# A change to a kernel

A Trainium2 kernel in raw Bass for eight cores. Each change is traced through the code before it is run; then its result is given, and at the end why.

## The inputs

From the reference program:

~~~python
D_MODEL = 1024
BATCH = 8
SEQ = 2048
DEPTH = 4
HEAD_DIM = 64
CONV_WIDTH = 3 * D_MODEL // 8
POOL_WIDTH = D_MODEL // 4
SGU_WIDTH = D_MODEL - CONV_WIDTH - POOL_WIDTH
CONV_HEADS = CONV_WIDTH // HEAD_DIM
SGU_HEADS = SGU_WIDTH // HEAD_DIM
POOL_WINDOWS = (2, 4, 8, 16)
POOL_GROUPS = len(POOL_WINDOWS)
POOL_GROUP_DIM = POOL_WIDTH // POOL_GROUPS
CONV_K = 3
CHUNK = 128
MIX_WIDTH = CONV_WIDTH + POOL_WIDTH + SGU_WIDTH
IN_WIDTH = 3 * CONV_WIDTH + POOL_WIDTH + 2 * SGU_WIDTH
D_FF = -(-8 * D_MODEL // (3 * 256)) * 256
ALPHA = float((2 * DEPTH) ** 0.25)
BETA = float((8 * DEPTH) ** -0.25)
LN_EPS = 1e-5
kernel_name = "hybrid_conv_pool_sgu_deepnorm"
def setup_inputs(seed: int = 0) -> dict:
    key = jax.random.key(seed)
    ks = jax.random.split(key, 16)
    f32 = jnp.float32
    nrm = lambda k, shape: jax.random.normal(k, shape, dtype=f32)
    x = nrm(ks[0], (BATCH, SEQ, D_MODEL))
    w_in = nrm(ks[1], (DEPTH, D_MODEL, IN_WIDTH)) * D_MODEL ** -0.5
    w_conv = nrm(ks[2], (DEPTH, CONV_K, CONV_WIDTH)) * CONV_K ** -0.5
    w_pool = nrm(ks[3], (DEPTH, POOL_GROUPS, POOL_GROUP_DIM, POOL_GROUP_DIM)) * POOL_GROUP_DIM ** -0.5
    pool_scale = 1.0 + 0.1 * nrm(ks[4], (DEPTH, POOL_WIDTH))
    sgu_ln_g = 1.0 + 0.1 * nrm(ks[5], (DEPTH, SGU_WIDTH))
    w_spatial = nrm(ks[6], (DEPTH, SGU_HEADS, CHUNK, CHUNK)) * CHUNK ** -0.5
    b_spatial = 1.0 + 0.1 * nrm(ks[7], (DEPTH, SGU_HEADS, CHUNK))
    w_o = nrm(ks[8], (DEPTH, MIX_WIDTH, D_MODEL)) * (MIX_WIDTH ** -0.5) * BETA
    ln1_g = 1.0 + 0.1 * nrm(ks[9], (DEPTH, D_MODEL))
    ln1_b = 0.02 * nrm(ks[10], (DEPTH, D_MODEL))
    w_gate_up = nrm(ks[11], (DEPTH, D_MODEL, 2 * D_FF)) * D_MODEL ** -0.5
    w_down = nrm(ks[12], (DEPTH, D_FF, D_MODEL)) * (D_FF ** -0.5) * BETA
    ln2_g = 1.0 + 0.1 * nrm(ks[13], (DEPTH, D_MODEL))
    ln2_b = 0.02 * nrm(ks[14], (DEPTH, D_MODEL))
    return {"x": x, "w_in": w_in, "w_conv": w_conv, "w_pool": w_pool,
            "pool_scale": pool_scale, "sgu_ln_g": sgu_ln_g, "w_spatial": w_spatial,
            "b_spatial": b_spatial, "w_o": w_o, "ln1_g": ln1_g, "ln1_b": ln1_b,
            "w_gate_up": w_gate_up, "w_down": w_down, "ln2_g": ln2_g, "ln2_b": ln2_b}
~~~

## The kernel

This version passes the check below. Parts that the changes do not touch are left out, as marked.

~~~python
import numpy as np
import concourse.bass as bass
import concourse.mybir as mybir
from concourse.bass_utils import run_bass_kernel_spmd
from contextlib import ExitStack
F32 = mybir.dt.float32
BF16 = mybir.dt.bfloat16
AF = mybir.ActivationFunctionType
ALU = mybir.AluOpType
AX = mybir.AxisListType.X
DEPTH = 4
D = 1024
SEQ = 2048
NT = 16
NG = 4
C0 = 384
PW = 256
SW = 384
DFF = 2816
NFF = DFF // 128
ALPHA = float((2 * DEPTH) ** 0.25)
EPS = 1e-5
POOL_WINDOWS = (2, 4, 8, 16)
SLABS = ((0, 12), (12, 10))
SLOTS = 8
LOADS = 77
CHUNKS = (("p", 0), ("p", 1), ("xa", 0), ("gc", 0), ("gb", 0), ("xa", 1), ("gc", 1), ("gb", 1),
          ("xa", 2), ("gc", 2), ("gb", 2), ("u", 0), ("u", 1), ("u", 2))
CHUNK_AT = {c: (q // 2, q % 2) for q, c in enumerate(CHUNKS)}
CHUNK_COL = {"xa": 0, "gb": C0, "gc": 2 * C0, "p": 3 * C0, "u": 3 * C0 + PW}
V_COL = 3 * C0 + PW + SW
# ... lines 32 to 45 left out
def vtile(l, i):
    return 16 * l + i
def pair(l, n, c):
    return 2 * (4 * l + n) + c
def triple(l, n, j):
    return 3 * (4 * l + n) + j
def unit(l, n, u):
    return 5 * (4 * l + n) + u
def otile(l, i, nh):
    return 96 * l + 2 * i + nh
def dtile(l, h, s, i, nh):
    return 96 * l + 32 + 16 * (2 * h + s) + 2 * i + nh
def norm(l, w, i):
    return 32 * l + 16 * w + i
def group(l, h, m):
    return 22 * (2 * l + h) + m
def gload(h, m):
    return 11 + 33 * h + m + (6 if m >= 12 else 0)
def dload(h, s, q):
    return 11 + 33 * h + (12, 28)[s] + q
def build_program():
    nc = bass.Bass("TRN2", target_bir_lowering=False, dynamic_dma_scratch_size=4096)
    dr = lambda name, shape, dt=F32, kind="ExternalInput": nc.dram_tensor(name, shape, dt, kind=kind)
# ... lines 69 to 87 left out
    with ExitStack() as es:
        sb = lambda n, s, d=F32: es.enter_context(nc.sbuf_tensor(n, s, d))
        sem = lambda n: es.enter_context(nc.semaphore(n))
        X = sb("X", [128, NT, D])
        XT = sb("XT", [128, 8, SEQ], BF16)
        BIG = sb("BIG", [128, 8 * SEQ], BF16)
        W = [sb(f"W{r}", [128, 2048], BF16) for r in range(SLOTS)]
        VW = sb("VW", [128, 3, 1536], BF16)
        GBUF = sb("GBUF", [128, D])
        BBUF = sb("BBUF", [128, D])
        ident_b = sb("ident_b", [128, 128], BF16)
        maskT = sb("maskT", [128, 128])
        WMT = sb("WMT", [128, 6, 128], BF16)
        BT = sb("BT", [128, 3, 128])
        GSG = [sb(f"GSG{p}", [128, 3]) for p in range(2)]
        WC = [sb(f"WC{p}", [128, 3, 3]) for p in range(2)]
        PSC = [sb(f"PSC{p}", [128, 2]) for p in range(2)]
        WPBD = [sb(f"WPBD{p}", [128, 2, 128], BF16) for p in range(2)]
        PINV = sb("PINV", [128, 2, 16])
        PINVW = sb("PINVW", [128, 2])
        FLAG = sb("FLAG", [128, 1])
        CNH = sb("CNH", [128, 8])
        CEPS = sb("CEPS", [128, 8])
        HALO = sb("HALO", [128, 5, 16])
        VN = [sb(f"VN{p}", [128, SW], BF16) for p in range(5)]
        XB = [sb(f"XB{p}", [128, D], BF16) for p in range(2)]
        SQ = sb("SQ", [128, D], BF16)
        VR = sb("VR", [128, 4 * SW])
        TR = sb("TR", [128, 6 * 528])
        ER = sb("ER", [128, 3 * 512])
        SM = [sb(f"SM{p}", [128, 8, 6]) for p in range(6)]
        MV = sb("MV", [128, 32, 6])
        PS = [es.enter_context(nc.psum_tensor(f"P{b}", [128, 512], F32)) for b in range(8)]
        VB = [VR[:, SW * p:SW * (p + 1)] for p in range(4)]
        TB = [TR[:, 528 * p:528 * (p + 1)] for p in range(6)]
        EB = [ER[:, 512 * p:512 * (p + 1)] for p in range(3)]
        MIX = BIG[:].rearrange("p (k t) -> p k t", t=SEQ)
        ACT_ = BIG[:, 0:12 * 1024].rearrange("p (k t) -> p k t", t=1024)
        SPARE = [BIG[:, 12 * 1024 + 1024 * q:12 * 1024 + 1024 * (q + 1)].bitcast(F32) for q in range(4)]
        FU = [VR[:, 0:512], VR[:, 512:1024]]
        FV = [VR[:, 1024:1536], EB[0]]
        FW = [EB[1], EB[2]]
        FG = [SPARE[0], SPARE[1]]
        BX = TR[:, 0:3072].bitcast(BF16).rearrange("p (j k t) -> p j k t", j=3, t=512)
# ... lines 132 to 148 left out
        def slot(l, pos):
            return (LOADS * l + pos) % SLOTS
        def loaded(l, pos):
            return 16 * ((LOADS * l + pos) // SLOTS + 1)
        def used_up(k):
# ... lines 154 to 164 left out
            if p < 18:
                return m_out, dtile(l, h, 0, 7, 1) + 1
            if p < 28:
                return m_fu2, group(l, h, p - 6) + 1
            return m_out, dtile(l, h, 1, 7, 1) + 1
        def tset(l, n, u):
            s = 3 * (unit(l, n, u) % 2)
            return TB[s], TB[s + 1], TB[s + 2]
        def set_free(l, n, u):
            k = unit(l, n, u) - 2
            if k < 0:
                return None
            g, q = divmod(k, 5)
            return (m_po, 2 * g + q + 1) if q < 2 else (v_conv, 3 * g + q - 2 + 1)
        v3 = lambda h: h.rearrange("p (h d) -> p h d", d=64)
        def tensor_program(e):
            freed = []
            def bank(key, done, value):
                k = len(freed)
                if k >= 8:
                    e.wait_ge(*freed[k - 8])
                freed.append((done, value))
                where[key] = k % 8
                return PS[k % 8]
            def transposes(q):
                e.wait_ge(v_cast0, q + 1)
                o = bank(("t", q), a_xt, q + 1)[:].bitcast(BF16).rearrange("p (k t) -> p k t", t=128)
                for k in range(8):
                    r = e.transpose(o[:, k, :], XB[q % 2][:, k * 128:(k + 1) * 128], ident_b[:])
                r.then_inc(m_tr, 1)
            def value_tile(l, i):
# ... lines 196 to 198 left out
                if l == 0:
                    e.wait_ge(a_xt, i + 1)
                else:
                    e.wait_ge(d_xt[i % 2], 16 * (norm(l - 1, 1, i) // 2 + 1))
                o = bank(("v", vtile(l, i)), v_sum, 2 * vtile(l, i) + 2)
                for k in range(8):
# ... lines 205 to 207 left out
            def chunk(l, n, c, j, signal, done, value):
                pos, half = CHUNK_AT[(c, j)]
                if n == 0 and half == 0:
                    e.wait_ge(d_w[slot(l, pos)], loaded(l, pos))
                o = bank((c, l, n, j), done, value)
                w = W[slot(l, pos)][:].rearrange("p (h kc n) -> p h kc n", h=2, n=128)
                for k in range(8):
                    r = e.matmul(o[:], lhsT=w[:, half, k, :], rhs=XT[:, k, n * 512:(n + 1) * 512], start=(k == 0), stop=(k == 7))
                r.then_inc(signal, 1)
            def pool_out(l, n, c):
                if n == 0 and c == 0:
                    e.wait_ge(d_wp, 64 * (l + 1))
                e.wait_ge(v_pd, pair(l, n, c) + 1)
                z, ta, tb = tset(l, n, c)
                o = bank(("po", l, n, c), a_po, pair(l, n, c) + 1)
                e.matmul(o[:], lhsT=WPBD[l % 2][:, c, :], rhs=ta.bitcast(BF16)[:, 0:512], start=True, stop=True).then_inc(m_po, 1)
            def spatial(l, n, j):
                if j == 0:
                    e.wait_ge(v_vn, vtile(l, 4 * n + 3) + 1)
                    if n == 0:
                        e.wait_ge(v_wmt, 2 * (l + 1))
                o = bank(("sg", l, n, j), v_sg, triple(l, n, j) + 1)
                for t in range(4):
                    vn = VN[vtile(l, 4 * n + t) % 5]
                    for h in range(2):
                        r = e.matmul(o[64 * h:64 * h + 64, t * 128:(t + 1) * 128], lhsT=vn[:, (2 * j + h) * 64:(2 * j + h + 1) * 64], rhs=WMT[:, 2 * j + h, :],
                                     start=True, stop=True)
                r.then_inc(m_sg, 1)
            def out_tile(l, i, nh):
                if i == 0 and nh == 0:
                    for q in range(4):
                        e.wait_ge(d_w[slot(l, 7 + q)], loaded(l, 7 + q))
                if nh == 0 and i % 4 == 0:
                    n = i // 4
                    e.wait_ge(v_conv, triple(l, n, 2) + 1)
                    e.wait_ge(a_po, pair(l, n, 1) + 1)
                    e.wait_ge(v_sg, triple(l, n, 2) + 1)
                k0 = otile(l, i, nh)
                o = bank(("o", k0), v_res, k0 + 1)
                for k in range(8):
                    w = W[slot(l, 7 + k // 2)][:].rearrange("p (kc n) -> p kc n", n=D)
                    r = e.matmul(o[:], lhsT=MIX[:, k, i * 128:(i + 1) * 128], rhs=w[:, k % 2, nh * 512:(nh + 1) * 512], start=(k == 0), stop=(k == 7))
                r.then_inc(m_out, 1)
            def gate_up(l, h, m):
# ... lines 252 to 258 left out
                def product(o, lhs, rhs, first, signal):
                    for k in range(4):
                        r = e.matmul(o[:], lhsT=lhs[:, k, :], rhs=rhs(k), start=(first and k == 0), stop=(k == 3), skip_group_check=not first)
                    r.then_inc(signal, 1)
                ou = bank(("fu", g), v_t22, g + 1)
# ... lines 264 to 276 left out
            def down(l, h, s):
                m0, nk = SLABS[s]
                for q in range(nk // 2):
                    e.wait_ge(d_w[slot(l, dload(h, s, q))], loaded(l, dload(h, s, q)))
                ws = [W[slot(l, dload(h, s, q))][:].rearrange("p (kc n) -> p kc n", n=D) for q in range(nk // 2)]
                def products(o, i, nh, ks):
                    for k in ks:
                        r = e.matmul(o[:], lhsT=ACT_[:, k, i * 128:(i + 1) * 128], rhs=ws[k // 2][:, k % 2, nh * 512:(nh + 1) * 512], start=(k == 0), stop=(k == nk - 1))
                    return r
                e.wait_ge(g_o2, group(l, h, m0 + nk - 2) + 1)
                first = [bank(("o", dtile(l, h, s, 0, nh)), v_res, dtile(l, h, s, 0, nh) + 1) for nh in range(2)]
                for nh in range(2):
                    products(first[nh], 0, nh, range(nk - 1))
                e.wait_ge(g_o1, group(l, h, m0 + nk - 1) + 1)
                e.wait_ge(g_o2, group(l, h, m0 + nk - 1) + 1)
                for nh in range(2):
                    products(first[nh], 0, nh, (nk - 1,)).then_inc(m_out, 1)
                for i in range(1, 8):
                    for nh in range(2):
                        o = bank(("o", dtile(l, h, s, i, nh)), v_res, dtile(l, h, s, i, nh) + 1)
                        products(o, i, nh, range(nk)).then_inc(m_out, 1)
            e.wait_ge(v_id, 1)
            for q in range(4):
                transposes(q)
            for l in range(DEPTH):
                for n in range(NG):
                    first = l == 0 and n < NG - 1
                    for t in range(4):
                        value_tile(l, 4 * n + t)
                    if l > 0:
                        e.wait_ge(d_xt[0], 16 * (norm(l - 1, 1, 4 * n + 2) // 2 + 1))
                    chunk(l, n, "p", 0, m_p, a_p, pair(l, n, 0) + 1)
                    chunk(l, n, "p", 1, m_p, a_p, pair(l, n, 1) + 1)
# ... lines 310 to 325 left out
                for h in range(2):
                    for s, (m0, nm) in enumerate(SLABS):
                        for m in range(m0, m0 + nm):
                            gate_up(l, h, m)
                        down(l, h, s)
        def scalar_program(e):
            def evict(q):
                e.wait_ge(m_tr, q + 1)
                p = PS[where[("t", q)]][:].bitcast(BF16).rearrange("p (k t) -> p k t", t=128)
                e.activation(out=XT[:, :, q * 128:(q + 1) * 128], in_=p, func=AF.Copy).then_inc(a_xt, 1)
            def value_gelu(l, i):
                k = vtile(l, i)
                e.wait_ge(m_v, k + 1)
                if k >= 4:
                    e.wait_ge(v_vn, k - 4 + 1)
                p = PS[where[("v", k)]]
                e.activation(out=VB[k % 4], in_=p[:, 0:SW], func=AF.Gelu).then_inc(a_vg, 1)
                e.wait_ge(a_vg, k + 1)
                e.activation(out=p[:, 0:SW], in_=VB[k % 4], func=AF.Square).then_inc(a_vq, 1)
            def pool_in(l, n, c):
                e.wait_ge(m_p, pair(l, n, c) + 1)
                e.wait_ge(g_halo, unit(l, n, c) + 1)
                z, ta, tb = tset(l, n, c)
                e.activation(out=z[:, 16:528], in_=PS[where[("p", l, n, c)]][:], func=AF.Copy).then_inc(a_p, 1)
            def pool_out(l, n, c):
                e.wait_ge(m_po, pair(l, n, c) + 1)
                e.activation(out=MIX[:, 3 + c, n * 512:(n + 1) * 512], in_=PS[where[("po", l, n, c)]][:], func=AF.Identity,
                             scale=PSC[l % 2][:, c:c + 1]).then_inc(a_po, 1)
            def conv_xa(l, n, j):
                e.wait_ge(m_xa, triple(l, n, j) + 1)
                e.wait_ge(g_halo, unit(l, n, 2 + j) + 1)
                z, ta, tb = tset(l, n, 2 + j)
                e.activation(out=ta[:, 0:512], in_=PS[where[("xa", l, n, j)]][:], func=AF.Copy).then_inc(a_xa, 1)
            def conv_tap(l, n, j):
                e.wait_ge(v_z, triple(l, n, j) + 1)
                z, ta, tb = tset(l, n, 2 + j)
                e.activation(out=tb[:, 0:512], in_=z[:, 16:528], func=AF.Copy, scale=WC[l % 2][:, j, 2:3]).then_inc(a_tb, 1)
            def gate_gelu(l, n, j):
                k = triple(l, n, j)
                e.wait_ge(m_u, k + 1)
                if k >= 3:
                    e.wait_ge(v_sg, k - 3 + 1)
                e.activation(out=EB[j], in_=PS[where[("u", l, n, j)]][:], func=AF.Gelu).then_inc(a_u, 1)
            def squares(l, w, i):
                k = norm(l, w, i)
                e.wait_ge(v_nm, k + 1)
                e.activation(out=SQ[:], in_=X[:, i, :], func=AF.Square, bias=MV[:, k % 32, 2:3], accum_out=MV[:, k % 32, 3:4]).then_inc(a_sq, 1)
            def cast(l, w, i):
                k = norm(l, w, i)
                if l == DEPTH - 1 and w == 1:
                    return
                e.wait_ge(v_beta, k + 1)
                if k >= 2:
                    e.wait_ge(d_xt[k % 2], 16 * (k // 2))
                else:
                    e.wait_ge(m_tr, 16)
                e.activation(out=XB[k % 2][:], in_=X[:, i, :], func=AF.Copy).then_inc(a_cast, 1)
            def copy_u(g):
                e.wait_ge(m_fu, g + 1)
                if g >= 2:
                    e.wait_ge(g_o1, g - 2 + 1)
                e.activation(out=FU[g % 2], in_=PS[where[("fu", g)]][:], func=AF.Copy).then_inc(a_fu, 1)
            def copy_v(g):
                e.wait_ge(m_fv, g + 1)
                if g >= 2:
                    e.wait_ge(g_o2, g - 2 + 1)
                e.activation(out=FV[g % 2], in_=PS[where[("fv", g)]][:], func=AF.Copy).then_inc(a_fv, 1)
            def copy_w(g):
                e.wait_ge(m_fv2, g + 1)
                e.activation(out=FW[g % 2], in_=PS[where[("fv", g)]][:], func=AF.Copy).then_inc(a_fw, 1)
            def silu_1(g):
                e.wait_ge(v_c11, g + 1)
                e.activation(out=FG[g % 2], in_=PS[where[("fx", g)]][:], func=AF.Silu).then_inc(a_g1, 1)
            def silu_2(g):
                e.wait_ge(g_c22, g + 1)
                e.activation(out=FV[g % 2], in_=FV[g % 2], func=AF.Silu).then_inc(a_g2, 1)
            for q in range(4):
                evict(q)
            for l in range(DEPTH):
                e.wait_ge(d_par, 144 * (l + 1))
                for n in range(NG):
                    first = l == 0 and n < NG - 1
                    for t in range(4):
                        if n == 0 and l > 0 and t < 3:
                            cast(l - 1, 1, 13 + t)
                        value_gelu(l, 4 * n + t)
                    pool_in(l, n, 0)
                    pool_in(l, n, 1)
                    if first:
                        evict(4 * n + 4)
                    for j in range(3):
                        conv_xa(l, n, j)
                        conv_tap(l, n, j)
                        if j < 2:
                            pool_out(l, n, j)
                        if first:
                            evict(4 * n + 5 + j)
                    for j in range(3):
                        gate_gelu(l, n, j)
                for i in range(NT):
                    squares(l, 0, i)
                    if 3 <= i < 11:
                        cast(l, 0, i - 3)
                for h in range(2):
                    for s, (m0, nm) in enumerate(SLABS):
                        for m in range(m0, m0 + nm):
                            g = group(l, h, m)
                            copy_u(g)
                            copy_v(g)
                            if m > m0:
                                silu_2(g - 1)
                            if m % 2 == 0 and 2 <= m < 18:
                                cast(l, h, (0 if h else 8) + (m - 2) // 2)
                            copy_w(g)
                            silu_1(g)
                        silu_2(g)
                        if s == 1:
                            for i in range(8):
                                squares(l, 1, 8 * h + i)
                                if h == 1 and i >= 3:
                                    cast(l, 1, 8 * h + i - 3)
        def vector_program(e):
            chain = [0]
            def value_stats(l, i):
                k = vtile(l, i)
                r = lambda q: SM[k % 6][:, q, :]
                e.wait_ge(a_vq, k + 1)
                e.tensor_reduce(out=r(0), in_=v3(VB[k % 4]), axis=AX, op=ALU.add).then_inc(v_sum, 1)
                e.tensor_reduce(out=r(1), in_=v3(PS[where[("v", k)]][:, 0:SW]), axis=AX, op=ALU.add).then_inc(v_sum, 1)
                e.wait_ge(v_sum, 2 * k + 1)
                e.tensor_scalar(out=r(2), in0=r(0), scalar1=1.0 / 64, scalar2=None, op0=ALU.mult).then_inc(v_mean, 1)
                e.wait_ge(v_mean, k + 1)
                e.tensor_tensor(out=r(3), in0=r(2), in1=r(2), op=ALU.mult).then_inc(v_m2, 1)
                e.wait_ge(v_m2, k + 1)
                e.wait_ge(v_sum, 2 * k + 2)
                e.scalar_tensor_tensor(out=r(4), in0=r(1), scalar=1.0 / 64, in1=r(3), op0=ALU.mult, op1=ALU.subtract).then_inc(v_var, 1)
            def value_norm(l, i):
                k = vtile(l, i)
                e.wait_ge(g_vsub, k + 1)
                e.wait_ge(g_vpow, k + 1)
                if k >= 5:
                    e.wait_ge(m_sg, 3 * ((k - 5) // 4) + 3)
                e.tensor_tensor(out=v3(VN[k % 5][:]), in0=v3(VB[k % 4]), in1=SM[k % 6][:, 6, :].unsqueeze(2).to_broadcast([128, 6, 64]), op=ALU.mult).then_inc(v_vn, 1)
            def follow(inst):
                chain[0] += 1
                inst.then_inc(v_pch, 1)
            def pooling(l, n, c):
                z, ta, tb = tset(l, n, c)
                e.wait_ge(g_padd, pair(l, n, c) + 1)
                sh, st = (2, 3) if c == 0 else (8, 15)
                if c == 1:
                    follow(e.tensor_tensor(out=tb[:, 3:528], in0=ta[:, 3:528], in1=ta[:, 1:526], op=ALU.add))
                    e.wait_ge(v_pch, chain[0])
                    follow(e.tensor_tensor(out=ta[:, 7:528], in0=tb[:, 7:528], in1=tb[:, 3:524], op=ALU.add))
                    e.wait_ge(v_pch, chain[0])
                follow(e.scalar_tensor_tensor(out=tb[:, st:528], in0=ta[:, st - sh:528 - sh], scalar=FLAG[:, 0:1], in1=ta[:, st:528], op0=ALU.mult, op1=ALU.add))
                e.wait_ge(v_pch, chain[0])
                db = ta.bitcast(BF16)
                d = e.scalar_tensor_tensor(out=db[:, 0:512], in0=tb[:, 16:528], scalar=PINVW[:, c:c + 1], in1=z[:, 16:528], op0=ALU.mult, op1=ALU.subtract)
                if n == 0:
                    follow(e.tensor_tensor(out=ta[:, 512:528], in0=tb[:, 16:32], in1=PINV[:, c, :], op=ALU.mult))
                    e.wait_ge(v_pch, chain[0])
                    d = e.tensor_tensor(out=db[:, 0:16], in0=ta[:, 512:528], in1=z[:, 16:32], op=ALU.subtract)
                d.then_inc(v_pd, 1)
            def conv_z(l, n, j):
                k = triple(l, n, j)
                z, ta, tb = tset(l, n, 2 + j)
                e.wait_ge(m_gc, k + 1)
                e.wait_ge(a_xa, k + 1)
                e.tensor_tensor(out=z[:, 16:528], in0=PS[where[("gc", l, n, j)]][:], in1=ta[:, 0:512], op=ALU.mult).then_inc(v_z, 1)
            def conv_taps(l, n, j):
                k = triple(l, n, j)
                z, ta, tb = tset(l, n, 2 + j)
                e.wait_ge(a_tb, k + 1)
                e.scalar_tensor_tensor(out=tb[:, 0:512], in0=z[:, 15:527], scalar=WC[l % 2][:, j, 1:2], in1=tb[:, 0:512], op0=ALU.mult, op1=ALU.add).then_inc(v_y, 1)
                e.wait_ge(v_y, 2 * k + 1)
                e.scalar_tensor_tensor(out=tb[:, 0:512], in0=z[:, 14:526], scalar=WC[l % 2][:, j, 0:1], in1=tb[:, 0:512], op0=ALU.mult, op1=ALU.add).then_inc(v_y, 1)
            def conv_out(l, n, j):
                k = triple(l, n, j)
                z, ta, tb = tset(l, n, 2 + j)
                e.wait_ge(m_gb, k + 1)
                e.wait_ge(v_y, 2 * k + 2)
                e.tensor_tensor(out=MIX[:, j, n * 512:(n + 1) * 512], in0=PS[where[("gb", l, n, j)]][:], in1=tb[:, 0:512], op=ALU.mult).then_inc(v_conv, 1)
            def spatial_bias(l, n, j):
                k = triple(l, n, j)
                m = PS[where[("sg", l, n, j)]][:].rearrange("p (a t) -> p a t", t=128)
                e.wait_ge(m_sg, k + 1)
                e.scalar_tensor_tensor(out=m, in0=m, scalar=GSG[l % 2][:, j:j + 1], in1=BT[:, j, :].unsqueeze(1).to_broadcast([128, 4, 128]),
                                       op0=ALU.mult, op1=ALU.add).then_inc(v_sga, 1)
            def spatial_gate(l, n, j):
                k = triple(l, n, j)
                e.wait_ge(v_sga, k + 1)
                e.wait_ge(a_u, k + 1)
                e.tensor_tensor(out=MIX[:, 5 + j, n * 512:(n + 1) * 512], in0=PS[where[("sg", l, n, j)]][:], in1=EB[j], op=ALU.mult).then_inc(v_sg, 1)
            def spatial_weights(l):
                e.wait_ge(d_wsp, 32 * (l + 1))
                if l > 0:
                    e.wait_ge(m_sg, triple(l - 1, 3, 2) + 1)
                for k in range(2):
                    e.tensor_tensor(out=WMT[:, 3 * k:3 * k + 3, :], in0=SPARE[2 + k][:, 0:384].rearrange("p (h t) -> p h t", t=128),
                                    in1=maskT[:].unsqueeze(1).to_broadcast([128, 3, 128]), op=ALU.mult).then_inc(v_wmt, 1)
            def residual(k, i, nh, alpha, kn):
                xs = X[:, i, nh * 512:(nh + 1) * 512]
                e.wait_ge(m_out, k + 1)
                e.scalar_tensor_tensor(out=xs, in0=xs, scalar=alpha, in1=PS[where[("o", k)]][:], op0=ALU.mult, op1=ALU.add,
                                       accum_out=None if kn is None else MV[:, kn % 32, nh:nh + 1]).then_inc(v_res, 1)
            def mean(l, w, i):
                k = norm(l, w, i)
                last = otile(l, i, 1) if w == 0 else dtile(l, i // 8, 1, i % 8, 1)
                e.wait_ge(v_res, last + 1)
                mv = MV[:, k % 32, :]
                e.tensor_scalar(out=mv[:, 2:3], in0=mv[:, 0:1], scalar1=mv[:, 1:2], scalar2=-1.0 / D, op0=ALU.add, op1=ALU.mult).then_inc(v_nm, 1)
            def variance(l, w, i):
                k = norm(l, w, i)
                mv = MV[:, k % 32, :]
                e.wait_ge(a_sq, k + 1)
                e.tensor_scalar(out=mv[:, 4:5], in0=mv[:, 3:4], scalar1=1.0 / D, scalar2=EPS, op0=ALU.mult, op1=ALU.add).then_inc(v_ve, 1)
            def gamma(l, w, i):
                k = norm(l, w, i)
                if i == 0:
                    e.wait_ge(d_gb, 32 * (2 * l + w + 1))
                e.wait_ge(a_sq, k + 1)
                e.scalar_tensor_tensor(out=X[:, i, :], in0=X[:, i, :], scalar=MV[:, k % 32, 2:3], in1=GBUF[:], op0=ALU.add, op1=ALU.mult).then_inc(v_gam, 1)
            def beta(l, w, i):
                k = norm(l, w, i)
                e.wait_ge(v_gam, k + 1)
                e.wait_ge(g_lpow, k + 1)
                e.scalar_tensor_tensor(out=X[:, i, :], in0=X[:, i, :], scalar=MV[:, k % 32, 5:6], in1=BBUF[:], op0=ALU.mult, op1=ALU.add).then_inc(v_beta, 1)
            def token_sums(l, h, c):
                at = 1024 * h + 256 * c
                for i in (8 * h + 2 * c, 8 * h + 2 * c + 1, 8 * h + 4 + 2 * c, 8 * h + 5 + 2 * c):
                    k = norm(l, 0, i)
                    e.wait_ge(d_xt[k % 2], 16 * (k // 2 + 1))
                if l + h > 0:
                    e.wait_ge(m_fu2, group(l, h, 0))
                cols = slice(256 * c, 256 * c + 256)
                n1 = XT[:, :, at:at + 256].rearrange("p (b k) t -> p b k t", b=2)
                n2 = XT[:, :, at + 512:at + 768].rearrange("p (b k) t -> p b k t", b=2)
                e.scalar_tensor_tensor(out=BX[:, 0, :, cols], in0=n1[:, 0], scalar=-1.0, in1=n2[:, 1], op0=ALU.mult, op1=ALU.subtract).then_inc(v_bread, 1)
                e.tensor_tensor(out=BX[:, 1:3, :, cols], in0=n1, in1=n2, op=ALU.add).then_inc(v_bread, 1)
                e.wait_ge(v_bread, 2 * (2 * (2 * l + h) + c) + 2)
                b12_b21 = [[8 * SEQ, 128], [4 * SEQ - 512, 2], [SEQ, 4], [1, 256]]
                b22_b11 = [[8 * SEQ, 128], [-4 * SEQ - 512, 2], [SEQ, 4], [1, 256]]
                e.tensor_tensor(out=bass.AP(XT, at + 512, b12_b21), in0=bass.AP(XT, at + 512, b12_b21), in1=bass.AP(XT, 4 * SEQ + at + 512, b22_b11),
                                op=ALU.subtract).then_inc(v_bsum, 1)
            def weight_sums_1(l, h, m):
                g = group(l, h, m)
                pos = gload(h, m)
                w = W[slot(l, pos)]
                e.wait_ge(d_w[slot(l, pos)], loaded(l, pos))
                if g >= 3:
                    e.wait_ge(m_fu2, g - 3 + 1)
                b = w[:].rearrange("p (b n) -> p b n", n=512)
                s = VW[:, g % 3, :].rearrange("p (b n) -> p b n", n=512)
                e.tensor_tensor(out=s[:, 0:2, :], in0=bass.AP(w, 0, [[2048, 128], [1024, 2], [1, 512]]), in1=b[:, 3, :].unsqueeze(1).to_broadcast([128, 2, 512]), op=ALU.add).then_inc(v_wread, 1)
                e.tensor_tensor(out=s[:, 2, :], in0=b[:, 0, :], in1=b[:, 1, :], op=ALU.add).then_inc(v_wread, 1)
            def weight_sums_2(l, h, m):
                e.wait_ge(v_wread, 2 * group(l, h, m) + 2)
                w = W[slot(l, gload(h, m))]
                e.tensor_tensor(out=bass.AP(w, 512, [[2048, 128], [512, 2], [1, 512]]), in0=bass.AP(w, 512, [[2048, 128], [-512, 2], [1, 512]]),
                                in1=bass.AP(w, 1536, [[2048, 128], [-512, 2], [1, 512]]), op=ALU.subtract).then_inc(v_wsum, 1)
            def sum_21(g):
                e.wait_ge(m_fx, g + 1)
                e.wait_ge(a_fu, g + 1)
                e.tensor_tensor(out=FU[g % 2], in0=PS[where[("fx", g)]][:], in1=FU[g % 2], op=ALU.add).then_inc(v_c21, 1)
            def sum_12(g):
                e.wait_ge(m_fy, g + 1)
                e.wait_ge(a_fv, g + 1)
                e.tensor_tensor(out=FV[g % 2], in0=PS[where[("fy", g)]][:], in1=FV[g % 2], op=ALU.add).then_inc(v_c12, 1)
            def sum_11(g):
                e.wait_ge(m_fx2, g + 1)
                e.wait_ge(a_fw, g + 1)
                e.tensor_tensor(out=PS[where[("fx", g)]][:], in0=PS[where[("fx", g)]][:], in1=FW[g % 2], op=ALU.subtract).then_inc(v_c11, 1)
            def part_22(g):
                e.wait_ge(m_fu2, g + 1)
                e.wait_ge(v_c11, g + 1)
                e.tensor_tensor(out=FW[g % 2], in0=FW[g % 2], in1=PS[where[("fu", g)]][:], op=ALU.add).then_inc(v_t22, 1)
            def cast_in(i):
                e.wait_ge(d_x[i], 16)
                if i >= 2:
                    e.wait_ge(m_tr, i - 2 + 1)
                e.tensor_copy(out=XB[i % 2][:], in_=X[:, i, :]).then_inc(v_cast0, 1)
            def late_norm(l, h, m):
                if m < 16:
                    (beta if m % 2 else gamma)(l, h, (0 if h else 8) + m // 2)
            e.wait_ge(d_id, 16)
            e.tensor_copy(out=ident_b[:], in_=VB[0][:, 0:128]).then_inc(v_id, 1)
            for i in range(4):
                cast_in(i)
            e.wait_ge(d_const, 64)
            spatial_weights(0)
            for l in range(DEPTH):
                e.wait_ge(d_par, 144 * (l + 1))
                for n in range(NG):
                    first = l == 0 and n < NG - 1
                    for t in range(4):
                        if n == 0 and l > 0 and t < 2:
                            if t == 0:
                                variance(l - 1, 1, 15)
                                gamma(l - 1, 1, 15)
                            beta(l - 1, 1, 14 + t)
                        value_stats(l, 4 * n + t)
                        if t >= 2:
                            value_norm(l, 4 * n + t - 2)
                    if first:
                        cast_in(4 * n + 4)
                    pooling(l, n, 0)
                    value_norm(l, 4 * n + 2)
                    value_norm(l, 4 * n + 3)
                    conv_z(l, n, 0)
                    if first:
                        cast_in(4 * n + 5)
                    pooling(l, n, 1)
                    conv_taps(l, n, 0)
                    conv_z(l, n, 1)
                    conv_out(l, n, 0)
                    if first:
                        cast_in(4 * n + 6)
                    conv_taps(l, n, 1)
                    conv_z(l, n, 2)
                    conv_out(l, n, 1)
                    if first:
                        cast_in(4 * n + 7)
                    conv_taps(l, n, 2)
                    spatial_bias(l, n, 0)
                    conv_out(l, n, 2)
                    spatial_gate(l, n, 0)
                    spatial_bias(l, n, 1)
                    spatial_bias(l, n, 2)
                    spatial_gate(l, n, 1)
                    spatial_gate(l, n, 2)
                for i in range(NT + 1):
                    if i < NT:
                        residual(otile(l, i, 0), i, 0, ALPHA, norm(l, 0, i))
                        residual(otile(l, i, 1), i, 1, ALPHA, norm(l, 0, i))
                    if i >= 1:
                        variance(l, 0, i - 1)
                    if i < NT:
                        mean(l, 0, i)
                    if 1 <= i < 9:
                        gamma(l, 0, i - 1)
                    if 2 <= i < 10:
                        beta(l, 0, i - 2)
                    if i in (11, 12):
                        weight_sums_1(l, 0, i - 11)
                        weight_sums_2(l, 0, i - 11)
                    if i in (13, 14):
                        token_sums(l, 0, i - 13)
                for h in range(2):
                    for s, (m0, nm) in enumerate(SLABS):
                        for m in range(m0, m0 + nm):
                            g = group(l, h, m)
                            if m + 2 < m0 + nm:
                                weight_sums_1(l, h, m + 2)
                            sum_21(g)
                            sum_12(g)
                            if m + 2 < m0 + nm:
                                weight_sums_2(l, h, m + 2)
                            late_norm(l, h, m)
                            sum_11(g)
                            part_22(g)
                        if h == 0 and s == 0 and l + 1 < DEPTH:
                            spatial_weights(l + 1)
                        for i in range(8):
                            t = 8 * h + i
                            for nh in range(2):
                                residual(dtile(l, h, s, i, nh), t, nh, ALPHA if s == 0 else 1.0, norm(l, 1, t) if s == 1 else None)
                            if s == 1:
                                if i >= 1:
                                    variance(l, 1, t - 1)
                                mean(l, 1, t)
                                if h == 0 and i in (3, 4):
                                    token_sums(l, 1, i - 3)
                                if h == 1 and i >= 1:
                                    gamma(l, 1, t - 1)
                                if h == 1 and i >= 2:
                                    beta(l, 1, t - 2)
                            if i in (5, 6):
                                if s == 0:
                                    weight_sums_1(l, h, 12 + i - 5)
                                    weight_sums_2(l, h, 12 + i - 5)
                                elif h == 0:
                                    weight_sums_1(l, 1, i - 5)
                                    weight_sums_2(l, 1, i - 5)
                        if s == 1 and h == 0:
                            variance(l, 1, 7)
            variance(DEPTH - 1, 1, 15)
            gamma(DEPTH - 1, 1, 15)
            beta(DEPTH - 1, 1, 14)
            beta(DEPTH - 1, 1, 15)
        def gpsimd_program(e):
            issued = [0]
            def loads_to(k):
                while issued[0] < min(k, LOADS * DEPTH):
                    k0 = issued[0]
                    l, pos = divmod(k0, LOADS)
                    if pos < 7:
                        src = w_c_d[l, pos]
                    elif pos < 11:
                        src = w_o_d[l, pos - 7]
                    else:
                        p = (pos - 11) % 33
                        src = w_gu_d[l, p] if p < 12 else w_dn_d[l, p - 12] if p < 18 else w_gu_d[l, p - 6] if p < 28 else w_dn_d[l, p - 22]
                    if k0 >= SLOTS:
                        e.wait_ge(*used_up(k0 - SLOTS))
                    e.dma_start(out=W[k0 % SLOTS][:], in_=src).then_inc(d_w[k0 % SLOTS], 16)
                    issued[0] += 1
            def value_weights(l):
                if l > 0:
                    e.wait_ge(m_fu2, group(l - 1, 1, 21) + 1)
                for q in range(2):
                    e.dma_start(out=VW[:, q, :], in_=w_v_d[l, q]).then_inc(d_v[q], 16)
            def pool_weights(l):
                for c in range(2):
                    for h in range(2):
                        e.dma_start(out=WPBD[l % 2][h * 64:(h + 1) * 64, c, h * 64:(h + 1) * 64], in_=w_pool_d[l, 2 * c + h]).then_inc(d_wp, 16)
            def value_sub(l, i):
                k = vtile(l, i)
                e.wait_ge(v_mean, k + 1)
                e.tensor_tensor(out=v3(VB[k % 4]), in0=v3(VB[k % 4]), in1=SM[k % 6][:, 2, :].unsqueeze(2).to_broadcast([128, 6, 64]),
                                op=ALU.subtract).then_inc(g_vsub, 1)
            def value_rstd(l, i):
                k = vtile(l, i)
                r = lambda q: SM[k % 6][:, q, :]
                e.wait_ge(v_var, k + 1)
                e.tensor_tensor(out=r(5), in0=r(4), in1=CEPS[:, 0:6], op=ALU.add).then_inc(g_veps, 1)
                e.wait_ge(g_veps, k + 1)
                e.tensor_tensor(out=r(6), in0=r(5), in1=CNH[:, 0:6], op=ALU.pow).then_inc(g_vpow, 1)
            def halo(l, n, u):
                z, ta, tb = tset(l, n, u)
                free = set_free(l, n, u)
                if free is not None:
                    e.wait_ge(*free)
                if n == 0 and u == 0 and l > 0:
                    e.wait_ge(m_fu2, group(l - 1, 1, 21) + 1)
                if n == 0:
                    e.memset(z[:, 0:16], 0.0).then_inc(g_halo, 1)
                else:
                    e.wait_ge(g_keep, (3 * l + n - 1) * 5 + u + 1)
                    e.tensor_copy(out=z[:, 0:16], in_=HALO[:, u, :]).then_inc(g_halo, 1)
            def keep(l, n, u):
                if n < NG - 1:
                    z, ta, tb = tset(l, n, u)
                    if u < 2:
                        e.wait_ge(a_p, pair(l, n, u) + 1)
                    else:
                        e.wait_ge(v_z, triple(l, n, u - 2) + 1)
                    e.tensor_copy(out=HALO[:, u, :], in_=z[:, 512:528]).then_inc(g_keep, 1)
            def pool_add(l, n, c):
                z, ta, tb = tset(l, n, c)
                e.wait_ge(a_p, pair(l, n, c) + 1)
                e.wait_ge(g_halo, unit(l, n, c) + 1)
                e.tensor_tensor(out=ta[:, 1:528], in0=z[:, 1:528], in1=z[:, 0:527], op=ALU.add).then_inc(g_padd, 1)
            def rstd(l, w, i):
                k = norm(l, w, i)
                e.wait_ge(v_ve, k + 1)
                e.tensor_tensor(out=MV[:, k % 32, 5:6], in0=MV[:, k % 32, 4:5], in1=CNH[:, 0:1], op=ALU.pow).then_inc(g_lpow, 1)
            def gated(l, h, m):
                g = group(l, h, m)
                ml = m - 12 if m >= 12 else m
                e.wait_ge(v_t22, g + 1)
                e.wait_ge(v_c12, g + 1)
                e.tensor_tensor(out=FW[g % 2], in0=FV[g % 2], in1=FW[g % 2], op=ALU.subtract).then_inc(g_c22, 1)
                e.wait_ge(a_g1, g + 1)
                e.wait_ge(v_c21, g + 1)
                e.tensor_tensor(out=ACT_[:, ml, 0:512], in0=FG[g % 2], in1=FU[g % 2], op=ALU.mult).then_inc(g_o1, 1)
                e.wait_ge(a_g2, g + 1)
                e.wait_ge(g_c22, g + 1)
                e.tensor_tensor(out=ACT_[:, ml, 512:1024], in0=FV[g % 2], in1=FW[g % 2], op=ALU.mult).then_inc(g_o2, 1)
# ... lines 795 to 802 left out
            for l in range(DEPTH):
                base = LOADS * l
                for n in range(NG):
                    for t in range(4):
                        if n == 0 and l > 0 and t == 0:
                            rstd(l - 1, 1, 15)
                        value_sub(l, 4 * n + t)
# ... lines 810 to 834 left out
                for h in range(2):
                    f0 = base + 11 + 33 * h
                    for s, (m0, nm) in enumerate(SLABS):
                        loads_to(f0 + (8, 26)[s])
                        for m in range(m0, m0 + nm):
                            gated(l, h, m)
                            loads_to(f0 + m + (9 if s == 0 else 15))
                        if s == 0:
                            loads_to(f0 + 20)
                        else:
                            loads_to(f0 + 36)
                            if h == 1 and l + 1 < DEPTH:
                                value_weights(l + 1)
                            for i in range(8 if h == 0 else 7):
                                rstd(l, 1, 8 * h + i)
            rstd(DEPTH - 1, 1, 15)
        def sync_program(e):
            def norm_params(l, w):
                for buf, name in ((GBUF, f"ln{w + 1}_g"), (BBUF, f"ln{w + 1}_b")):
                    e.dma_start(out=buf[:], in_=bass.AP(ln_h[name], l * D, [[0, 128], [1, D]])).then_inc(d_gb, 16)
            def mixer_params(l):
                p = l % 2
                for k in range(2):
                    e.dma_start(out=SPARE[2 + k][:, 0:384].rearrange("p (h t) -> p h t", t=128), in_=w_spT_d[l][:, 3 * k:3 * k + 3, :]).then_inc(d_wsp, 16)
                for j in range(3):
                    for h in range(2):
                        e.dma_start(out=BT[64 * h:64 * h + 64, j, :], in_=bass.AP(b_sp_h, l * 768 + (2 * j + h) * 128, [[0, 64], [1, 128]])).then_inc(d_par, 16)
                e.dma_start(out=GSG[p][:], in_=sgu_gT_d[l]).then_inc(d_par, 16)
                e.dma_start(out=WC[p][:], in_=w_convT_d[l]).then_inc(d_par, 16)
                e.dma_start(out=PSC[p][:], in_=pscale_d[l]).then_inc(d_par, 16)
            def transpose(l, w, i):
                k = norm(l, w, i)
                e.wait_ge(a_cast, k + 1)
                if w == 1:
                    e.wait_ge(m_fu2, group(l, i // 8, 21) + 1)
                else:
                    e.wait_ge(m_u, triple(l, 3, 2) + 1)
                e.dma_start_transpose(out=XT[:, :, i * 128:(i + 1) * 128], in_=XB[k % 2][:]).then_inc(d_xt[k % 2], 16)
            e.dma_start(out=VB[0][:, 0:128], in_=c_ident_d).then_inc(d_id, 16)
            for i in range(NT):
                e.dma_start(out=X[:, i, :], in_=x_d[i * 128:(i + 1) * 128, :]).then_inc(d_x[i], 16)
                if i == 3:
                    e.dma_start(out=maskT[:], in_=c_maskT_d).then_inc(d_const, 16)
                    e.dma_start(out=PINV[:], in_=c_pinv_d).then_inc(d_const, 16)
                    e.dma_start(out=PINVW[:], in_=c_pinvw_d).then_inc(d_const, 16)
                    e.dma_start(out=FLAG[:], in_=c_flag_d).then_inc(d_const, 16)
                    mixer_params(0)
            norm_params(0, 0)
            for l in range(DEPTH):
                for i in range(NT):
                    transpose(l, 0, i)
                    if i == 12 and l + 1 < DEPTH:
                        e.wait_ge(m_out, otile(l, 15, 1) + 1)
                        mixer_params(l + 1)
                e.wait_ge(v_beta, norm(l, 0, 15) + 1)
                norm_params(l, 1)
                if l + 1 < DEPTH:
                    for i in range(NT):
                        transpose(l, 1, i)
                    norm_params(l + 1, 0)
            for i in range(NT):
                e.wait_ge(v_beta, norm(DEPTH - 1, 1, i) + 1)
                e.dma_start(out=out_d[i * 128:(i + 1) * 128, :], in_=X[:, i, :]).then_inc(d_out, 16)
            e.wait_ge(d_out, 16 * NT)
        with nc.Block() as block:
            block.tensor(tensor_program)
            block.scalar(scalar_program)
            block.vector(vector_program)
            block.gpsimd(gpsimd_program)
            block.sync(sync_program)
    return nc
def _host_inputs(inputs, b):
    f = lambda a: np.ascontiguousarray(np.asarray(a, dtype=np.float32))
    w_in = np.asarray(inputs["w_in"])
    col = lambda c, n=128: w_in[:, :, c:c + n].reshape(DEPTH, 8, 128, n).transpose(0, 2, 1, 3)
    chunks = [col(CHUNK_COL[k] + 128 * j) for k, j in CHUNKS]
    pairs = np.stack([np.stack(chunks[q:q + 2], axis=2) for q in range(0, 14, 2)], axis=1)
    wv = col(V_COL, SW).reshape(DEPTH, 128, 2, 4 * SW).transpose(0, 2, 1, 3)
    gu = np.asarray(inputs["w_gate_up"]).reshape(DEPTH, 8, 128, 2, NFF, 128).transpose(0, 4, 2, 3, 1, 5)
    m = {
        "x": f(inputs["x"][b]),
        "w_chunks": f(pairs.reshape(DEPTH, 7, 128, 2048)),
        "w_v": f(wv),
        "w_convT": f(np.asarray(inputs["w_conv"]).reshape(DEPTH, 3, 3, 128).transpose(0, 3, 2, 1)),
        "w_pool": f(inputs["w_pool"]),
        "pool_scaleT": f(np.asarray(inputs["pool_scale"]).reshape(DEPTH, 2, 128).transpose(0, 2, 1)),
        "sgu_ln_gT": f(np.asarray(inputs["sgu_ln_g"]).reshape(DEPTH, 3, 128).transpose(0, 2, 1)),
        "w_spatialT": f(np.asarray(inputs["w_spatial"]).transpose(0, 3, 1, 2)),
        "b_spatial": f(inputs["b_spatial"]),
        "w_o_t": f(np.asarray(inputs["w_o"]).reshape(DEPTH, 4, 2, 128, D).transpose(0, 1, 3, 2, 4).reshape(DEPTH, 4, 128, 2048)),
        "ln1_g": f(inputs["ln1_g"]), "ln1_b": f(inputs["ln1_b"]),
        "ln2_g": f(inputs["ln2_g"]), "ln2_b": f(inputs["ln2_b"]),
        "w_gu_t": f(gu.reshape(DEPTH, NFF, 128, 2048)),
        "w_dn_t": f(np.asarray(inputs["w_down"]).reshape(DEPTH, NFF // 2, 2, 128, D).transpose(0, 1, 3, 2, 4).reshape(DEPTH, NFF // 2, 128, 2048)),
    }
    m.update(_const_inputs())
    return m
_NC_CACHE = {}
def kernel(**inputs):
    key = "full"
    if key not in _NC_CACHE:
        _NC_CACHE[key] = build_program()
    nc = _NC_CACHE[key]
    in_maps = [_host_inputs(inputs, b) for b in range(8)]
    res = run_bass_kernel_spmd(nc, in_maps, core_ids=list(range(8)))
    out = np.stack([np.asarray(r["out"], dtype=np.float32) for r in res.results], axis=0)
    return out
~~~

## The check

Each version is built for the chip and then run in the instruction-level simulator with its race detector on. The run must end, and the outputs must be finite and agree with the reference within bounds. A version can fail by a data race, a semaphore race, a deadlock, NaN or inf, wrong values, a read of memory that it has not written, or a refusal by the build. The simulator fills memory that was never written with NaN and refuses most reads of bytes that still belong to an earlier tile.

## Change 1, to the kernel above

~~~diff
--- before.py
+++ after.py
@@ -434,11 +434,12 @@
                             copy_v(g)
                             if m > m0:
                                 silu_2(g - 1)
-                            if m % 2 == 0 and 2 <= m < 18:
-                                cast(l, h, (0 if h else 8) + (m - 2) // 2)
                             copy_w(g)
                             silu_1(g)
                         silu_2(g)
+                        if s == 0:
+                            for i in range(8):
+                                cast(l, h, i + (0 if h else 8))
                         if s == 1:
                             for i in range(8):
                                 squares(l, 1, 8 * h + i)
@@ -605,9 +606,6 @@
                 if i >= 2:
                     e.wait_ge(m_tr, i - 2 + 1)
                 e.tensor_copy(out=XB[i % 2][:], in_=X[:, i, :]).then_inc(v_cast0, 1)
-            def late_norm(l, h, m):
-                if m < 16:
-                    (beta if m % 2 else gamma)(l, h, (0 if h else 8) + m // 2)
             e.wait_ge(d_id, 16)
             e.tensor_copy(out=ident_b[:], in_=VB[0][:, 0:128]).then_inc(v_id, 1)
             for i in range(4):
@@ -675,22 +673,25 @@
                     for s, (m0, nm) in enumerate(SLABS):
                         for m in range(m0, m0 + nm):
                             g = group(l, h, m)
-                            if m + 2 < m0 + nm:
-                                weight_sums_1(l, h, m + 2)
                             sum_21(g)
                             sum_12(g)
                             if m + 2 < m0 + nm:
+                                weight_sums_1(l, h, m + 2)
                                 weight_sums_2(l, h, m + 2)
-                            late_norm(l, h, m)
                             sum_11(g)
                             part_22(g)
                         if h == 0 and s == 0 and l + 1 < DEPTH:
                             spatial_weights(l + 1)
                         for i in range(8):
                             t = 8 * h + i
-                            for nh in range(2):
-                                residual(dtile(l, h, s, i, nh), t, nh, ALPHA if s == 0 else 1.0, norm(l, 1, t) if s == 1 else None)
-                            if s == 1:
+                            if s == 0:
+                                gamma(l, h, i + (0 if h else 8))
+                                residual(dtile(l, h, 0, i, 0), t, 0, ALPHA, None)
+                                beta(l, h, i + (0 if h else 8))
+                                residual(dtile(l, h, 0, i, 1), t, 1, ALPHA, None)
+                            else:
+                                residual(dtile(l, h, 1, i, 0), t, 0, 1.0, norm(l, 1, t))
+                                residual(dtile(l, h, 1, i, 1), t, 1, 1.0, norm(l, 1, t))
                                 if i >= 1:
                                     variance(l, 1, t - 1)
                                 mean(l, 1, t)
@@ -883,7 +884,7 @@
             for l in range(DEPTH):
                 for i in range(NT):
                     transpose(l, 0, i)
-                    if i == 12 and l + 1 < DEPTH:
+                    if i == 7 and l + 1 < DEPTH:
                         e.wait_ge(m_out, otile(l, 15, 1) + 1)
                         mixer_params(l + 1)
                 e.wait_ge(v_beta, norm(l, 0, 15) + 1)
~~~

### Trace

1. Hunks in order.
 - Scalar, feed-forward loop: the `cast(l, h, ...)` at even `m` from 2 to 16 goes. Eight casts come after slab 0's last `silu_2(g)` (XB, `a_cast`, `d_xt`, `v_beta`).
 - Vector: `late_norm` is removed.
 - Vector, gate loop: `weight_sums_1(l, h, m + 2)` moves behind `sum_21` and `sum_12` (VW, `v_wread`), and the `late_norm` call goes.
 - Vector, slab 0 of down: `gamma`, `residual` 0, `beta`, `residual` 1 per `i` (X, MV, `v_gam`, `v_beta`, `v_res`). Slab 1 keeps its order under `else`.
 - Sync: `mixer_params(l + 1)` moves from after transpose 12 to after transpose 7 (SPARE[2], SPARE[3], BT, GSG, WC, PSC; `d_wsp`, `d_par`).

2. Which tiles are normalized? The old call passed `h` as `w`. At `h=0` it was norm 0, tiles 8..15; at `h=1` norm 1, tiles 0..7. The new calls pass `(l, h, i + (0 if h else 8))`: i=0 gives (l,0,8) then (l,1,0); i=7 gives (l,0,15) then (l,1,7). Coverage is the same. `v_gam` and `v_beta` count in order of k: for l=0, k=8..15, then 16..23, then k=24 from `gamma(l, 1, t - 1)` at t=9. The counts match `k + 1`.

3. Does the new block mix tiles? At h=0 the residual works on t=0..7 while the norm works on 8..15; at h=1 the residual takes 8..15 and the norm 0..7. They are disjoint in X. MV rows are k%32 = 8..15, then 16..23, and slab 0 residuals pass `None` as accumulator.

4. Do the moved norms have their inputs? `gamma` waits `a_sq >= k + 1`. Squares (l,0,0..15) are issued before the feed-forward loop, and squares (l,1,0..7) in scalar's h=0, s=1 block. `beta` waits `v_gam >= k + 1`, then `g_lpow >= k + 1`. For (l,1,0..7) the `rstd` calls follow gpsimd's h=0, s=1 gates and need `v_ve`, which `variance(l, 1, 7)` at the end of vector's h=0 completes. For (l,0,8..15) the `rstd` calls lie in the omitted part of gpsimd_program. The printed feed-forward loop has none for w=0, and the diff does not touch that part. `gamma(l, 1, 0)` waits `d_gb >= 32 * (2 * l + 2)`. Sync loads that after `v_beta >= norm(l, 0, 15) + 1`, which the h=0 slab 0 block reaches, so GBUF and BBUF are also not overwritten early.

5. Same-engine dependences: the Trainium skill says that the Vector pipeline flush does not make a read after a write safe, so the semaphores matter. `beta` reads X from `gamma` behind `v_gam`. `gamma` reads X from the mixer residual behind `v_res` to `v_nm` to `a_sq`. The h=1 residual on tile 8 reads what `beta(l,0,8)` wrote: `v_beta` to `a_cast` to `d_xt`, which `token_sums(l,1,c)` waits for on Vector. The X read by `cast(l,0,8)` is ordered before that residual by the same chain. For tile 0 at h=0, `token_sums(l,0,c)` plays that role.

6. Can the scalar casts deadlock? At (l=0,h=0), scalar after `silu_2(g)` of m=11 calls `cast(0,0,8)`, k=8: it waits `v_beta >= 9` and `d_xt[0] >= 64`. Vector reaches `beta(0,0,8)` after residual dtile(0,0,0,0,0), which needs `m_out`. Tensor's `down` needs `g_o1` and `g_o2` of group 11. Gpsimd needs `a_g1` and `a_g2` of group 11, both issued by scalar before the casts. The remaining residuals free banks through `v_res`. No wait in that block needs a scalar instruction of slab 1. Vector's `weight_sums_1(l, h, 12)` and 13 at i=5,6 need loads f0+18 and f0+19, issued by `loads_to(f0 + m + 9)` after `gated` of m=10 and m=11, and `m_fu2` of groups 9 and 10. Nothing closes a cycle there.

7. Middle and last casts: `cast(0,0,12)`, k=12, waits for transpose k=10, which sync issues after `a_cast >= 11`. At h=1, `cast(0,1,0)`, k=16, waits `d_xt[0] >= 128`, so transpose 14 must be done. Sync next waits `v_beta >= 16`, loads norm_params(0,1), and issues `transpose(0,1,0)` behind `m_fu2 >= 22`, all of h=0. At l=3, w=1, `cast` returns at once, and sync goes straight to the output waits on `v_beta`. Because a cast waits for the transpose two back, each `d_xt[k % 2]` has one DMA in flight, so neither semaphore is met by a mixture of completions.

8. Suspicion: does Vector wait in `spatial_weights(l+1)` for a load that now depends on its own later beta? That call waits `d_wsp >= 32 * (l + 2)` before the slab 0 residuals. At the old i == 12 position, sync would first need transposes 8..12, whose casts now need betas after `spatial_weights`: a cycle. The last hunk changes this. At i == 7 sync needs only tiles 0..7, cast during the mixer residuals (`3 <= i < 11`), then `m_out >= otile(l, 15, 1) + 1`, which precedes every gate. The load arrives without the later betas.

9. Does that earlier load overwrite live bytes? SPARE[2] starts at BIG element 14336, inside MIX row 7. `m_out` for otile(l,15,1) follows all output matmuls, since the Trainium skill states that matmuls complete in program order. ACT_ covers elements 0..12287 and FG covers SPARE[0] and SPARE[1], so they do not overlap it. BT is read by `spatial_bias`, before `v_sga`, `v_sg` and the output tiles. GSG, WC and PSC change parity. The `m_out` wait is the same as before.
   Could it block token sums? Vector at i=13 waits for transposes 0..7, which sync issues before the `m_out` wait. That closes.

10. XT: transposes 8..15 now land during or after slab 0's down. Their old readers finish before `m_u >= triple(l,3,2) + 1`, and h=0 gates use columns 0..1023. `token_sums(l,1,c)` at h=0, s=1, i=3,4 waits `d_xt` of tiles 8..15, cast before scalar's slab 1. Its BX wait is `m_fu2 >= group(l,1,0)`, i.e. all of h=0.

11. Moved `weight_sums_1`: at m=0 it fills group 2; at m=9, group 11, the last in slab 0. It waits `m_fu2 >= g(m)`, so group m-1, which used the same VW third, is finished. `sum_21` and `sum_12` of m need products of group m, whose sums came earlier (0 and 1 from the mixer loop). Loads for m+2 are ahead: f0+8 before the loop, f0+m+8 after gated(m-1). `weight_sums_2` still waits `v_wread >= 2g + 2`. The inner waits of gate_up are left out, but group m does not need group m+2's sums by any printed signal.

12. Lost waits in the gate loop: scalar no longer gets `v_beta` or `d_xt` there. FU, FV, FW and FG reuse stands on `g_o1` of g-2 in `copy_u` and `g_o2` of g-2 in `copy_v`, both still ahead of `copy_w` and `silu_1`. Vector loses only `a_sq`, `v_gam`, `g_lpow` and `d_gb` waits, each repeated where the norms now stand.

13. Forecast: no fault stands. The riskiest new access is the moved load into SPARE[2] and SPARE[3], closed by `e.wait_ge(m_out, otile(l, 15, 1) + 1)`; its position at i == 7 also avoids the cycle of step 8. Arithmetic per tile is unchanged, so values should agree. The remaining risk is in the omitted lines.

Verdict before the run: it passes the check (chance of passing: 92 in 100).

### Result

The version passed the check.

## Why change 1 passed

A near version deadlocked:

~~~text
DeadlockException: Deadlock detected!
simulate(): machine quiescent with 5 timeline(s) still parked — deadlock:
  Core 0: DVE waits for SP, SP waits for ACT, ACT waits for DVE.
  Core 0: DVE is stuck at I-18724 (EventSemaphore, just before kernel.py:526): d_wsp (Sem119) is 32 and must be >= 64. SP I-28330 (DMACopy, kernel.py:859) would add 16, but comes 16 instructions after I-28314, where SP is stuck; 5 more instructions would add to it.
[cut]
~~~

From that version to this one:

~~~diff
--- before.py
+++ after.py
@@ -885,5 +885,5 @@
                 for i in range(NT):
                     transpose(l, 0, i)
-                    if i == 12 and l + 1 < DEPTH:
+                    if i == 7 and l + 1 < DEPTH:
                         e.wait_ge(m_out, otile(l, 15, 1) + 1)
                         mixer_params(l + 1)
~~~

The easiest place to break was `spatial_weights(l + 1)`, which Vector issues before the slab 0 residuals at `h == 0`. It waits `d_wsp, 32 * (l + 1)` with its own `l`, so 64 for layer 1. Change 1 moved the gamma and beta of tiles 8 to 13 behind that call, into the slab 0 block; those of tiles 14 and 15 were already behind it, in slab 1's gate loop. The load that raises `d_wsp` must therefore not depend on those betas.

`if i == 7 and l + 1 < DEPTH:` keeps that true. Sync issues `mixer_params` after transposes 0 to 7, whose casts run in the mixer loop (`3 <= i < 11`), and after `m_out` for the last output tile.

The near version has `i == 12`. Its message shows DVE at `d_wsp` 32, needing 64, with SP waiting for ACT and ACT for DVE. The load is 16 instructions after I-28314. Five transposes of three instructions plus the `m_out` wait make 16, so SP likely stands at the `a_cast` wait of transpose 8. ACT then likely stands at `cast(0, 0, 8)`, waiting `v_beta >= 9`, which Vector issues only after `spatial_weights(1)`. The cycle is in the code, and the message names its engines. The run of this version settles nothing about the chip.

The trace in hindsight. Step 8 decided it: it found the cycle at `i == 12` and the reason `i == 7` avoids it, and the near version's message bears this out.

Step 9 has one false detail: "at i=13 waits for transposes 0..7". `token_sums(l, 0, 0)` at i=13 names tiles 0, 1, 4 and 5; tiles 2, 3, 6 and 7 come with c=1 at i=14. The conclusion stands, as all eight transposes precede the `m_out` wait.

Step 4 left the w=0 `rstd` calls, and step 11 the inner waits of `gate_up`, to left-out lines; step 10's column range for the h=0 gates rests on them too. The pass settles those doubts for the simulated check.

To carry over. When normalization work moves behind a wait for a load on the same engine, follow the queue that issues that load: every transpose and cast ahead of it must be satisfiable without the moved work.
